# Transformer trunk with Strassen-style feed-forward blocks, top-k attention and gated mixing

A Trainium2 kernel in Tile, and a series of changes to it. Each change is traced through the code, then its result is given.

`tile_trunk` keeps the residual stream `H` in SBUF and runs four `ffn` blocks, `mixer_a` and `mixer_b` on it. `WeightStream` loads weight pieces ahead of use in the order of `PLAN`, splits each into a high and a low float32r part, and hands them to TensorE, which sums three products per block (`mul3`) in PSUM banks of the tags "acc" and "aux", four each. In `ffn`, `two_pairs` computes gate and up columns by seven products that accumulate in the banks `A`, `B` and `C`, with copies taken between products. Every `ffn` opens its own SBUF pool `fp`, from which the stream also draws some weight tiles through `W.spool`. Tile supplies the semaphores from reads and writes of tiles, and `tc.manual_schedule()` keeps the instructions in the order written.

## The inputs

The reference program's inputs, by name, type and shape:

~~~text
x: float32 [1, 512, 1024]
norm_g: float32 [2, 3, 1024]
final_g: float32 [1024]
ffn_w_in: float32 [2, 2, 1024, 5632]
ffn_w_out: float32 [2, 2, 2816, 1024]
rel_table: float32 [32, 8]
a_w_in: float32 [1, 1024, 3656]
a_w_out: float32 [1, 1024, 1024]
b_w_in: float32 [1, 1024, 6144]
b_b_in: float32 [1, 6144]
b_ln_g: float32 [1, 3072]
b_ln_b: float32 [1, 3072]
b_w_sp: float32 [1, 8, 128, 128]
b_b_sp: float32 [1, 8, 128]
b_w_out: float32 [1, 3072, 1024]
c_w_pw1: float32 [0, 1024, 2048]
c_b_pw1: float32 [0, 2048]
c_w_dw: float32 [0, 31, 1024]
c_b_dw: float32 [0, 1024]
c_ln_g: float32 [0, 1024]
c_ln_b: float32 [0, 1024]
c_w_pw2: float32 [0, 1024, 1024]
c_b_pw2: float32 [0, 1024]
d_w_in: float32 [0, 1024, 4608]
d_w_out: float32 [0, 512, 1024]
~~~

## The kernel

This version passes the check below. Parts that the changes do not touch are left out, as marked.

~~~python
import itertools
import math
from contextlib import ExitStack
import numpy as np
import concourse.bass as bass
import concourse.tile as tile
from concourse import mybir
from concourse.masks import make_identity
from concourse._compat import with_exitstack
F32 = mybir.dt.float32
F32R = mybir.dt.float32r
I32 = mybir.dt.int32
AF = mybir.ActivationFunctionType
ALU = mybir.AluOpType
PSUM = bass.MemoryType.PSUM
P = 128
D = 1024
S = 512
KD = D // P
NT = S // P
DFF = 2816
EPS = 1e-6
HEADS = 8
IDX_HEADS = 8
IDX_DIM = 64
TOPK = 128
BUCKETS = 32
MAX_DIST = 2048
BH = 3072
NBH = BH // P
GROUPS = 8
GT = NBH // GROUPS
MAGIC = float(0x5F3759DF)
NOT_CAUSAL = -3.0e38
TAKEN = -3.3e38
MASKED = -3.0e38
LOAD = 8
HALF = S // 2
CHUNKS = (3, 4, 3)
FFN_PLAN = "PPPP" + "SSS" + "P" * 8 + "SSSS" + "P" * 8 + "SSS" + "P" * 6
PLAN = FFN_PLAN + "P" * 37 + FFN_PLAN + FFN_PLAN + "P" * 72 + FFN_PLAN + "P" * 6
N_LOADS = sum(4 if k == "S" else 1 for k in PLAN)
N_PIECES = N_LOADS * LOAD
TBW = 640
class WeightStream:
    RINGS = {"raw": 4, "r22": 1, "w": 3, "x": 2}
    FORMS = 7
# ... lines 48 to 69 left out
    def _free(self, ring, below):
        used, n = self.used[ring], self.RINGS[ring]
        return len(used) < n or used[-n] < below
    def _load_to(self, n, between=None):
        while self.loaded < min(n, N_LOADS):
# ... lines 75 to 78 left out
            if ring == "r22":
                t = self.spool.tile([P, LOAD * P], F32, tag="r22", bufs=1, name=f"raw{i}")
            else:
                t = self.pool.tile([P, LOAD * P], F32, tag="raw", bufs=4, name=f"raw{i}")
# ... lines 83 to 92 left out
    def _parts(self, u, ring):
        pool = self.pool if ring == "w" else self.spool
        hi = pool.tile([P, LOAD * P], F32R, tag=ring + "hi", bufs=self.RINGS[ring], name=f"whi{u}")
        lo = pool.tile([P, LOAD * P], F32R, tag=ring + "lo", bufs=self.RINGS[ring], name=f"wlo{u}")
        self.used[ring].append(u)
        self.conv[u] = (hi, lo)
        return hi, lo
    def _split(self, src, hi, lo, s=slice(0, LOAD * P)):
        self.nc.scalar.activation(hi[:, s], src[:, s], AF.Copy)
        self.lo_engine.tensor_tensor(lo[:, s], src[:, s], hi[:, s].bitcast(F32), op=ALU.subtract)
    def start(self, between):
        self._load_to(1, between)
    def first_half(self):
        hi, lo = self._parts(0, "w")
        self._split(self.raw[0], hi, lo, slice(0, LOAD // 2 * P))
        self.converted = 1
    def _source(self, i, f):
# ... lines 110 to 113 left out
        if f == 1:
            self.sum = self.spool.tile([P, LOAD * P], F32, tag="wsum", bufs=1, name=f"wsum{i}")
# ... lines 116 to 153 left out
    def _next(self):
        self.current += 1
        u = self.current
        if u:
            self._convert_to(u + 1 + min(4, u + 1))
        assert self.converted > u
        return u
    def take(self, *specs):
        if self.at == LOAD:
            u, self.at = self._next(), 0
            assert self.units[u][0] == "P"
        if self.current == 0 and self.at == LOAD // 2:
            self._split(self.raw[0], *self.conv[0], slice(LOAD // 2 * P, LOAD * P))
            self._convert_to(2)
        s = slice(self.at * P, (self.at + len(specs)) * P)
        self.at += len(specs)
        assert self.at <= LOAD
# ... lines 171 to 173 left out
    def form(self, f, specs):
        assert self.at == LOAD
        u = self._next()
        assert self.units[u][0] == "F" and self.units[u][2] == f
        if f == 0:
            self.specs += specs
        return self.conv[u]
    def background_until(self, done):
        while not done():
            self.background.pop(0)()
@with_exitstack
def tile_trunk(ctx: ExitStack, tc, specs_out, xT, wst, gT, rel, onehot, bu, bv, lng, lnb, wspT, bsp, out):
    nc = tc.nc
    const = ctx.enter_context(tc.tile_pool(name="const", bufs=1))
    wpool = ctx.enter_context(tc.tile_pool(name="wpool", bufs=1))
    small = ctx.enter_context(tc.tile_pool(name="small", bufs=1))
    psum = ctx.enter_context(tc.tile_pool(name="psum", bufs=1, space=PSUM))
    dram = ctx.enter_context(tc.tile_pool(name="dram", bufs=1, space=bass.MemoryType.DRAM))
    ctx.enter_context(tc.manual_schedule())
    counter = [0]
    def uname(s):
        counter[0] += 1
        return f"{s}_{counter[0]}"
    def pad(pool, size):
        pool.tile([P, size // 4], F32, name=uname("pad"))
    W = WeightStream(nc, wpool, wst)
    mm = nc.tensor.matmul
    def bank(tag="acc"):
        return psum.tile([P, 512], F32, tag=tag, bufs=4, name=uname(tag))
    H = [const.tile([P, S], F32, name=f"h{j}") for j in range(KD)]
    pad(const, 480)
    XH = [const.tile([P, S], F32R, name=f"xh{j}") for j in range(KD)]
    XL = [const.tile([P, S], F32R, name=f"xl{j}") for j in range(KD)]
    pad(const, 32)
    pad(small, 32)
    g_sb = const.tile([P, 7, KD], F32, name="g_sb")
    nc.gpsimd.dma_start(g_sb, gT)
# ... lines 211 to 215 left out
    ident = const.tile([P, P], F32, name="ident")
    make_identity(nc, ident)
    ones = const.tile([P, P], F32, name="ones")
    nc.vector.memset(ones, 1.0)
    ones_r = const.tile([P, P], F32R, name="ones_r")
    nc.scalar.activation(ones_r, ones, AF.Copy)
    def rsqrt(v, shape):
        i = small.tile(shape, I32, tag=f"s0_{shape[1]}", bufs=1, name=uname("nwi"))
        t = small.tile(shape, F32, tag=f"s1_{shape[1]}", bufs=1, name=uname("nwt"))
        y = small.tile(shape, F32, tag=f"nwy{shape[1]}", bufs=1, name=uname("nwy"))
        nc.vector.tensor_scalar(i, v.bitcast(I32), 1, None, op0=ALU.logical_shift_right)
        nc.vector.tensor_scalar(y.bitcast(I32), i, -1.0, MAGIC, op0=ALU.mult, op1=ALU.add)
        for _ in range(3):
            nc.vector.tensor_tensor(t, y, y, op=ALU.mult)
            nc.vector.scalar_tensor_tensor(t, t, -0.5, v, op0=ALU.mult, op1=ALU.mult)
            nc.vector.scalar_tensor_tensor(y, t, 1.5, y, op0=ALU.add, op1=ALU.mult)
        return y
    acc = [None]
    def weigh(j, norm):
        g = g_sb[:, norm, j:j + 1]
        nc.scalar.activation(XH[j], H[j], AF.Copy, scale=g)
        nc.vector.scalar_tensor_tensor(XL[j], H[j], g, XH[j].bitcast(F32), op0=ALU.mult, op1=ALU.subtract)
    def square(j, s=slice(0, S), adder=nc.vector):
        if j == 0:
            if s.start == 0:
                acc[0] = small.tile([P, S], F32, tag="acc", bufs=1, name=uname("sqacc"))
            nc.scalar.activation(acc[0][:, s], H[j][:, s], AF.Square)
        else:
            sq = small.tile([P, S], F32, tag="s0_512", bufs=1, name=uname("sq"))
            nc.scalar.activation(sq[:, s], H[j][:, s], AF.Square)
            adder.tensor_tensor(acc[0][:, s], acc[0][:, s], sq[:, s], op=ALU.add)
    def prepare(j, norm):
        weigh(j, norm)
        square(j)
    def token_scale(tag="aux"):
        ah = small.tile([P, S], F32R, tag="s0_512", bufs=1, name=uname("ah"))
        al = small.tile([P, S], F32R, tag="s1_512", bufs=1, name=uname("al"))
        nc.scalar.activation(ah, acc[0], AF.Copy)
        nc.vector.tensor_tensor(al, acc[0], ah.bitcast(F32), op=ALU.subtract)
        ps = bank(tag)
        mm(ps, ones_r, ah, start=True, stop=False)
        mm(ps, ones_r, al, start=False, stop=True)
        v = small.tile([P, S], F32, tag="ms", bufs=1, name=uname("ms"))
        nc.vector.tensor_scalar(v, ps, 1.0 / D, EPS, op0=ALU.mult, op1=ALU.add)
        return rsqrt(v, [P, S])
    def as_columns(rb):
        ps = bank("aux")
        for t in range(NT):
            nc.tensor.transpose(ps[:, t * P:(t + 1) * P], rb[:, t * P:(t + 1) * P], ident)
        c = small.tile([P, NT], F32, tag="rcol", bufs=1, name=uname("rcol"))
        nc.vector.tensor_copy(c, ps.rearrange("p (t q) -> p t q", q=P)[:, :, 0])
        return c
    def mul3(ps, w, x, first, last, **kw):
        (wh, wl), (xh, xl) = w, x
        mm(ps, wh, xh, start=first, stop=False, **kw)
        mm(ps, wh, xl, start=False, stop=False, **kw)
        mm(ps, wl, xh, start=False, stop=last, **kw)
    def x_parts(k):
        return XH[k], XL[k]
    def group(banks, cols, K, spec, parts=x_parts, hooks={}, stop=True):
        for k in range(K):
            for ps, c in zip(banks, cols):
                mul3(ps, W.take(spec(k, c)), parts(k), k == 0, stop and k == K - 1)
            if k in hooks:
                hooks[k]()
        if K in hooks:
            hooks[K]()
    def single(ps, c, K, spec, parts=x_parts):
        for k in range(K):
            mul3(ps, W.take(spec(k, c)), parts(k), k == 0, k == K - 1)
    def split(src, hi, lo):
        nc.scalar.activation(hi, src, AF.Copy)
        nc.vector.tensor_tensor(lo, src, hi.bitcast(F32), op=ALU.subtract)
    def scale_columns(ps):
        for t in range(NT):
            mm(ps[:, t:t + 1], acc[0][:, t * P:(t + 1) * P], ones[:, :1], start=True, stop=True)
        v = small.tile([P, NT], F32, tag="vcol", bufs=1, name=uname("vcol"))
        nc.vector.tensor_scalar(v, ps[:, :NT], 1.0 / D, EPS, op0=ALU.mult, op1=ALU.add)
        return rsqrt(v, [P, NT])
    def scale_rows(rc, ps):
        for t in range(NT):
            mm(ps[:, t * P:(t + 1) * P], rc[:, t:t + 1].broadcast_to([P, P]), ident, start=True, stop=True)
        rb = small.tile([P, S], F32, tag="nwy512", bufs=1, name=uname("rb"))
        rh = small.tile([P, S], F32, tag="ms", bufs=1, name=uname("rh"))
        nc.scalar.activation(rb, ps, AF.Copy)
        nc.scalar.activation(rh, ps, AF.Copy, scale=0.5)
        return rb, rh
    def ffn(layer, which, norm, finish, begin=None, hooks=None, parts=1):
        NJ = DFF // P
        KP = KD // 2
        n1, n2 = slice(0, HALF), slice(HALF, S)
        with tc.tile_pool(name=uname("ffn"), bufs=1) as fp:
            W.spool = fp
            pad(fp, 352 if begin else 448)
            TH = [fp.tile([P, 4, HALF], F32R, name=uname("th")) for _ in range(KP)]
            TL = [fp.tile([P, 4, HALF], F32R, name=uname("tl")) for _ in range(KP)]
            def gate_tile():
                return fp.tile([P, 2, S], F32, tag="gate", bufs=2, name=uname("gate"))
            def y_tiles():
                return (fp.tile([P, 2, S], F32R, tag="yh", bufs=4, name=uname("yh")),
                        fp.tile([P, 2, S], F32R, tag="yl", bufs=4, name=uname("yl")))
            spare = y_tiles()
            pad(fp, 256)
            if begin:
                begin(spare)
            def sums(kp):
                xg, t = gate_tile(), gate_tile()
                for i in range(2):
                    k = 2 * kp + i
                    nc.scalar.activation(xg[:, i], H[k], AF.Copy, scale=g_sb[:, norm, k:k + 1])
                tt = nc.gpsimd.tensor_tensor
                tt(t[:, 0, n1], xg[:, 0, n2], xg[:, 0, n1], op=ALU.subtract)
                tt(t[:, 0, n2], xg[:, 1, n2], xg[:, 0, n2], op=ALU.subtract)
                tt(t[:, 1, n1], xg[:, 1, n2], t[:, 0, n1], op=ALU.subtract)
                tt(t[:, 1, n2], xg[:, 1, n1], t[:, 1, n1], op=ALU.subtract)
                split(t.rearrange("p a b -> p (a b)"), TH[kp].rearrange("p a b -> p (a b)"),
                      TL[kp].rearrange("p a b -> p (a b)"))
            def right(f, kp):
                if f in (0, 3, 5):
                    k, s = ((2 * kp, n1), (2 * kp + 1, n1), (2 * kp + 1, n2))[(0, 3, 5).index(f)]
                    return XH[k][:, s], XL[k][:, s]
                i = {1: 0, 4: 1, 2: 2, 6: 3}[f]
                return TH[kp][:, i], TL[kp][:, i]
            def spec_in(k, c):
                return ("ffn_w_in", (layer, which), k * P, [(0, c * P, P)])
            def spec_pairs(pair):
                return [spec_in(2 * kp + odd, col + pair + p)
                        for odd, col in ((0, 0), (0, NJ), (1, NJ), (1, 0)) for p in range(2) for kp in range(KP)]
            R, Y, later = {}, [], []
            def as_y(g):
                yh, yl = y_tiles()
                flat = "p a b -> p (a b)"
                nc.scalar.activation(yh.rearrange(flat), g.rearrange(flat), AF.Copy)
                later.append(lambda: nc.vector.tensor_tensor(yl.rearrange(flat), g.rearrange(flat),
                                                             yh.rearrange(flat).bitcast(F32), op=ALU.subtract))
                Y.append((yh, yl))
            def step():
                for _ in range(min(1, len(later))):
                    later.pop(0)()
            def flush():
                while later:
                    later.pop(0)()
            def plain_pairs(banks, g):
                for i in range(2):
                    nc.vector.tensor_tensor(g[:, i], banks[2 * i], R["b"], op=ALU.mult)
                nc.scalar.activation(g, g, AF.Silu)
                def up():
                    for i in range(2):
                        nc.vector.tensor_tensor(g[:, i], g[:, i], banks[2 * i + 1], op=ALU.mult)
                later.append(up)
                later.append(lambda: as_y(g))
            def two_pairs(pair, tag, between=()):
                A, B, C = bank(tag), bank(tag), bank(tag)
# ... lines 369 to 371 left out
                def product(f, ps, first, last):
                    wh, wl = W.form(f, specs)
                    for p in range(2):
                        for kp in range(KP):
                            s = slice((p * KP + kp) * P, (p * KP + kp + 1) * P)
                            mul3(ps[:, p * HALF:(p + 1) * HALF], (wh[:, s], wl[:, s]), right(f, kp),
                                 first and kp == 0 and p == 0, last and kp == KP - 1, skip_group_check=True)
                def copy(name, ps):
                    copies[name] = fp.tile([P, S], F32, tag=name, bufs=1, name=uname(name))
                    nc.scalar.activation(copies[name], ps, AF.Copy)
                def halves(x):
                    return x.rearrange("p (q n) -> p q n", n=HALF)
                between = list(between)
                def tick():
                    if between:
                        between.pop(0)()
                    step()
                product(0, A, True, True)
                copy("m1", A)
                tick()
                product(1, C, True, True)
                copy("m5", C)
                tick()
                product(2, A, False, True)
                copy("u2", A)
                tick()
                product(3, B, True, True)
                nc.vector.tensor_tensor(g[:, :, n1], halves(B), halves(copies["m1"]), op=ALU.add)
                tick()
                product(4, A, False, True)
                copy("u3", A)
                nc.gpsimd.tensor_tensor(copies["u3"], copies["u3"], copies["m5"], op=ALU.add)
                tick()
                product(5, C, False, True)
                nc.vector.tensor_tensor(g[:, :, n2], halves(C), halves(copies["u2"]), op=ALU.add)
                nc.gpsimd.tensor_tensor(g, g, R["b"].unsqueeze(1).broadcast_to([P, 2, S]), op=ALU.mult)
                tick()
                product(6, A, False, True)
                flush()
                def up():
                    nc.vector.tensor_tensor(g[:, :, n1], g[:, :, n1], halves(A), op=ALU.mult)
                    nc.vector.tensor_tensor(g[:, :, n2], g[:, :, n2], halves(copies["u3"]), op=ALU.mult)
                later.append(lambda: nc.scalar.activation(g, g, AF.Silu))
                later.append(up)
                later.append(lambda: as_y(g))
            def scale():
                R["ps"] = R.get("ps") or bank("aux")
                R["c"] = scale_columns(R["ps"])
            def spread():
                R["b"], R["h"] = scale_rows(R["c"], R["ps"])
            banks = [bank() for _ in range(4)]
            group(banks, [0, NJ, 1, NJ + 1], KD, spec_in,
                  hooks={k: lambda k=k: (hooks[k]() if hooks else None, k == 3 and not hooks and scale(),
                                         k == 5 and not hooks and spread(), k % 2 and sums(k // 2))
                         for k in range(KD)})
            g0 = gate_tile()
            if hooks:
                R["ps"] = bank("aux")
            done, n_dp = 0, 0
            for ci, dps in enumerate(CHUNKS):
                p0, Y[:] = done, []
                done += 2 * dps
                if ci == 0:
                    done += 2
                for i in range(dps):
                    pair = 2 + 2 * n_dp
                    between = ()
                    if n_dp == 0:
                        between = [scale, spread, lambda: plain_pairs(banks, g0)]
                        between = between if hooks else between[2:]
                    two_pairs(pair, "acc" if n_dp % 2 else "aux", between)
                    n_dp += 1
                flush()
                n_k = done - p0
                tag0 = "acc" if n_dp % 2 else "aux"
                tag1 = "aux" if n_dp % 2 else "acc"
                def spec_out(k, c, p0=p0):
                    return ("ffn_w_out", (layer, which), (p0 + k) * P, [(0, c * P, P)])
                end = ci == len(CHUNKS) - 1
                if end:
                    W.spool = None
                n = S // (parts if end else 1)
                for at in range(0, S, n):
                    s = slice(at, at + n)
                    def y_parts(k):
                        return Y[k // 2][0][:, k % 2, s], Y[k // 2][1][:, k % 2, s]
                    def add(j, ps):
                        t = gate_tile()[:, 0]
                        nc.vector.tensor_tensor(t[:, s], ps[:, s], R["h"][:, s], op=ALU.mult)
                        nc.vector.tensor_tensor(H[j][:, s], H[j][:, s], t[:, s], op=ALU.add)
                        if end:
                            finish(j, s)
                    first = [bank(tag0) for _ in range(4)]
                    group([ps[:, s] for ps in first], range(4), n_k, spec_out, y_parts)
                    for j in range(4):
                        add(j, first[j])
                    for j in range(4, KD):
                        ps = bank(tag1)
                        single(ps[:, s], j, n_k, spec_out, y_parts)
                        add(j, ps)
    def load_table(oh_sb):
        rel_sb = bp.tile([BUCKETS, HEADS], F32, name="rel_sb")
        nc.gpsimd.dma_start(rel_sb, rel)
        nc.gpsimd.dma_start(oh_sb, onehot)
        return rel_sb, oh_sb
    def bias_rows(rel_sb, oh_sb, oh):
        rows = bp.tile([HEADS, TBW], F32, name="rows")
        rh = bp.tile([BUCKETS, HEADS], F32R, name="rh")
        rl = bp.tile([BUCKETS, HEADS], F32R, name="rl")
        nc.scalar.activation(oh, oh_sb, AF.Copy)
        split(rel_sb, rh, rl)
        for s in (slice(0, TBW // 2), slice(TBW // 2, TBW)):
            ps = bank("aux")
            mm(ps[:HEADS, :TBW // 2], rh, oh[:, s], start=True, stop=False)
            mm(ps[:HEADS, :TBW // 2], rl, oh[:, s], start=False, stop=True)
            nc.vector.tensor_copy(rows[:, s], ps[:HEADS, :TBW // 2])
        d = dram.tile([HEADS, P, TBW], F32, name="dist")
        nc.gpsimd.dma_start(d, rows.unsqueeze(1).broadcast_to([HEADS, P, TBW]))
        return d
    def mixer_a(dist, next_norm):
# ... lines 492 to 494 left out
        def spec_a(k, c):
            if c == "kw":
                return ("a_w_in", (0,), k * P, [(0, KI0, IDX_DIM), (IDX_DIM, WI0, IDX_HEADS)])
            return ("a_w_in", (0,), k * P, [(0, c, P)])
        with ExitStack() as stack:
            ap = stack.enter_context(tc.tile_pool(name="mixa", bufs=1))
            V = [ap.tile([P, D], F32, name=f"v{t}") for t in range(NT)]
            score = {b: ap.tile([P, (b + 1) * P], F32, name=f"score{b}") for b in range(1, NT)}
            pad(ap, 352)
            rq = ap.tile([P, NT], F32, name="rq")
            caus = ap.tile([P, P], F32, name="caus")
# ... lines 506 to 509 left out
            R = {}
            def scale():
                R["b"] = token_scale("acc")
            kw = bank()
            pq = [bank("aux") for _ in range(4)]
            group([kw] + pq, ["kw"] + [QI0 + P * i for i in range(4)], KD, spec_a, hooks={1: scale})
            rb = R["b"]
            QK = {}
            def projections(heads, tag):
                for h in heads:
                    for which in range(2):
                        ps = bank(tag)
                        for k in range(KD):
                            mul3(ps, W.take(spec_a(k, which * D + h * P)), x_parts(k), k == 0, k == KD - 1)
                            yield
                        t = ap.tile([P, S], F32, tag="qk", bufs=12, name=uname("qk"))
                        if which:
                            nc.vector.tensor_tensor(t, ps, rb, op=ALU.mult)
                        else:
                            nc.scalar.activation(t, ps, AF.Copy)
                        QK[h, which] = t
            def max8(b, m):
                m[0] = ap.tile([P, 8], F32, tag="m8", bufs=4, name=uname("m8"))
                nc.vector.max(m[0], score[b])
            def replace8(b, m):
                nc.vector.match_replace(out=score[b], in_to_replace=m[0], in_values=score[b], imm_value=TAKEN)
            def to_mask(b):
                nc.vector.tensor_scalar(score[b], score[b], (TAKEN + NOT_CAUSAL) / 2, MASKED,
                                        op0=ALU.is_gt, op1=ALU.mult)
                mask[b] = score[b]
            def top_k(b):
                m = [None]
                return [lambda: max8(b, m), lambda: replace8(b, m)] * (TOPK // 8) + [lambda: to_mask(b)]
            def interleave(a, b):
                pairs = [f for ab in zip(a, b) for f in ab]
                n = min(len(a), len(b))
                return pairs + a[n:] + b[n:]
            with tc.tile_pool(name="mixai", bufs=1) as ip:
                ki = ip.tile([P, S], F32, name="ki")
                kh = ip.tile([P, S], F32R, name="kh")
                kl = ip.tile([P, S], F32R, name="kl")
                wiT = ip.tile([IDX_DIM + IDX_HEADS, S], F32, name="wiT")
                wi = ip.tile([P, NT, IDX_HEADS], F32, name="wi")
                lo, hi = slice(0, IDX_DIM), slice(IDX_DIM, P)
                wr = slice(IDX_DIM, IDX_DIM + IDX_HEADS)
                nc.vector.tensor_copy(wiT[wr], kw[wr])
                nc.vector.tensor_tensor(ki[lo], kw[lo], rb[lo], op=ALU.mult)
                nc.scalar.activation(ki[hi], ki[lo], AF.Copy)
                split(ki, kh, kl)
                pad(ip, 128)
                qs = []
                for h in range(IDX_HEADS):
                    a, b = (lo, hi) if h % 2 == 0 else (hi, lo)
                    t = ip.tile([P, S], F32R, name=f"qs{h}")
                    nc.scalar.activation(t[a], pq[h // 2][a], AF.Copy)
# ... lines 565 to 567 left out
                for i, _ in enumerate(projections(range(1), "acc")):
                    if i != KD:
                        continue
                    rc = R["c"] = as_columns(rb)
                    nc.vector.tensor_scalar(rq, rc, P ** -0.5, None, op0=ALU.mult)
                    pw = bank("aux")
                    for t in range(NT):
                        nc.tensor.transpose(pw[:, t * IDX_HEADS:(t + 1) * IDX_HEADS], wiT[wr, t * P:(t + 1) * P],
                                            ident[wr, wr])
                    for t in range(NT):
                        nc.vector.tensor_scalar(wi[:, t], pw[:, t * IDX_HEADS:(t + 1) * IDX_HEADS], rc[:, t:t + 1],
                                                rc[:, t:t + 1], op0=ALU.mult, op1=ALU.mult)
                    w = wi.rearrange("p t h -> p (t h)")
                    nc.vector.tensor_scalar(w, w, IDX_HEADS ** -0.5, None, op0=ALU.mult)
                def score_one(b, h):
# ... lines 583 to 588 left out
                    rl = ip.tile([P, S], F32, tag="rl", bufs=3, name=uname("rl"))
# ... lines 590 to 619 left out
            vp = stack.enter_context(tc.tile_pool(name="mixav", bufs=1))
            pad(vp, 352)
            O = {}
            first = []
            def spec_o(k, c):
                return ("a_w_out", (0,), k * P, [(0, c * P, P)])
            def out_first():
                first.extend(bank() for _ in range(4))
                for k in range(HEADS - 1):
                    while k not in O:
                        yield
                    for j in range(3):
                        mul3(first[j], W.take(spec_o(k, j)), O[k], k == 0, False)
                        yield
            fill = itertools.chain(projections(range(4, HEADS), "acc"), out_first())
            def filler(n):
                for _ in range(n):
                    next(fill, None)
            prob, tb, turned = {}, {}, {}
            def load_bias(h):
                t = vp.tile([P, S], F32, tag="tb", bufs=3, name=uname("tb"))
                nc.gpsimd.dma_start(t, bass.AP(tensor=dist.tensor, offset=dist.offset + h * P * TBW + P - 1,
                                               ap=[[TBW - 1, P], [1, S]]))
                tb[h] = t
            def logits(h, b):
# ... lines 645 to 647 left out
                lg = vp.tile([P, S], F32, tag="lg", bufs=2, name=uname("lg"))
                pr = vp.tile([P, S], F32, tag="pr", bufs=5, name=uname("pr"))
                st = vp.tile([P, 4], F32, tag="st", bufs=5, name=uname("st"))
# ... lines 651 to 658 left out
            def normalize(h, b):
                n = (b + 1) * P
                pr, st = prob[h, b]
                nc.vector.reciprocal(st[:, 3:4], st[:, 2:3])
                nc.vector.tensor_scalar(pr[:, :n], pr[:, :n], st[:, 3:4], None, op0=ALU.mult)
            def turn(h, b):
                n = (b + 1) * P
                pr, _ = prob.pop((h, b))
                ps = bank("aux")
                for j in range(b + 1):
                    nc.tensor.transpose(ps[:, j * P:(j + 1) * P], pr[:, j * P:(j + 1) * P], ident)
                pT = vp.tile([P, S], F32, tag="pT", bufs=2, name=uname("pT"))
                nc.scalar.activation(pT[:, :n], ps[:, :n], AF.Copy)
                turned[h, b] = pT
            po = [None]
            def values(h, b):
                if b == 0:
                    po[0] = first[3] if first else bank()
                pT = turned.pop((h, b))
                for j in range(b + 1):
                    mm(po[0][:, b * P:(b + 1) * P], V[j][:, h * P:(h + 1) * P], pT[:, j * P:(j + 1) * P],
                       start=j == 0, stop=j == b)
                if b == NT - 1:
                    oh = vp.tile([P, S], F32R, name=f"oh{h}")
                    ol = vp.tile([P, S], F32R, name=f"ol{h}")
                    split(po[0], oh, ol)
                    O[h] = (oh, ol)
# ... lines 686 to 707 left out
            def finish(j, ps):
                nc.vector.tensor_tensor(H[j], ps, H[j], op=ALU.add)
                prepare(j, next_norm)
# ... lines 711 to 723 left out
    def mixer_b(next_norm):
        with tc.tile_pool(name="mixb", bufs=1) as bp:
            V = [bp.tile([P, BH], F32, name=f"bv{t}") for t in range(NT)]
            wT = bp.tile([P, GROUPS, P], F32, name="wT")
            wsum = bp.tile([P, GROUPS, P], F32, name="wsum")
            bs = bp.tile([P, GROUPS, P], F32, name="bs")
            bu_sb = bp.tile([P, NBH], F32, name="bu_sb")
            lng_sb = bp.tile([P, NBH], F32, name="lng_sb")
            lnb_sb = bp.tile([P, NBH], F32, name="lnb_sb")
            stats = bp.tile([P, NT, 6, 6], F32, name="stats")
            mv = bp.tile([P, NT, 2], F32, name="mv")
            ve = bp.tile([P, NT], F32, name="ve")
            pad(bp, 96)
            R = {}
            with tc.tile_pool(name="mixbv", bufs=1) as vp:
                bias = vp.tile([P, BH], F32, name="bias")
# ... lines 740 to 748 left out
                for c in range(6):
                    tag = "aux" if c % 2 else "acc"
                    banks = [bank(tag) for _ in range(NT)]
                    for k in range(KD):
# ... lines 753 to 762 left out
                        if c == 1 and k == 3:
                            for g2 in range(2):
                                ps = bank("acc")
                                mm(ps, ones, wT.rearrange("p g t -> p (g t)")[:, g2 * 512:(g2 + 1) * 512],
                                   start=True, stop=True)
                                nc.scalar.activation(wsum.rearrange("p g t -> p (g t)")[:, g2 * 512:(g2 + 1) * 512],
                                                     ps, AF.Copy)
                    for t in range(NT):
                        z = vp.tile([P, 512], F32, tag="z", bufs=2, name=uname("z"))
                        sl = slice(c * 512, (c + 1) * 512)
                        nc.vector.scalar_tensor_tensor(z, banks[t], R["c"][:, t:t + 1], bias[:, sl],
                                                       op0=ALU.mult, op1=ALU.add)
# ... lines 775 to 777 left out
            for t in range(NT):
                nc.vector.bn_aggr(mv[:, t, :], stats[:, t].rearrange("p c s -> p (c s)"))
            nc.vector.tensor_scalar(ve, mv[:, :, 1], EPS, None, op0=ALU.add)
            rs = rsqrt(ve, [P, NT])
            normed = [0]
            def normalize(c, t):
                v = V[t][:, c * 512:(c + 1) * 512]
                nc.vector.tensor_scalar(v, v, mv[:, t, 0:1], rs[:, t:t + 1], op0=ALU.subtract, op1=ALU.mult)
                normed[0] += 1
            W.background += [lambda c=c, t=t: normalize(c, t) for c in range(6) for t in range(NT)]
            CH = 8
            with tc.tile_pool(name="mixbu", bufs=1) as up:
                Y = {}
                def u_part(d):
                    ps = bank("acc")
                    single(ps, d, KD, lambda k, c: ("b_w_in", (0,), k * P, [(0, c * P, P)]))
                    u = up.tile([P, S], F32, tag="u", bufs=3, name=uname("u"))
                    nc.vector.tensor_tensor(u, ps, rb, op=ALU.mult)
                    nc.scalar.activation(u, u, AF.Gelu_apprx_tanh, bias=bu_sb[:, d:d + 1])
                    return u
                def gated(d, u):
                    g = d // GT
                    W.background_until(lambda: normed[0] >= NT * (d // 4 + 1))
                    ps = bank("aux")
                    for t in range(NT):
                        mm(ps[:, t * P:(t + 1) * P], V[t][:, d * P:(d + 1) * P], wT[:, g, :], start=True, stop=True)
                    t1 = up.tile([P, P], F32, tag="t1", bufs=2, name=uname("t1"))
                    nc.vector.scalar_tensor_tensor(t1, wsum[:, g, :], lnb_sb[:, d:d + 1], bs[:, g, :],
                                                   op0=ALU.mult, op1=ALU.add)
                    y = up.tile([P, NT, P], F32, tag="y", bufs=1, name=uname("y"))
# ... lines 808 to 812 left out
                    yh = up.tile([P, S], F32R, tag="byh", bufs=CH + 1, name=uname("byh"))
                    yl = up.tile([P, S], F32R, tag="byl", bufs=CH + 1, name=uname("byl"))
                    split(yf, yh, yl)
                    Y[d] = (yh, yl)
                def out_part(ch):
                    d0 = ch * CH
                    last = d0 + CH == NBH
                    def spec(k, c):
                        return ("b_w_out", (0,), (d0 + k) * P, [(0, c * P, P)])
                    banks = {j: bank("acc") for j in range(4)} if last else {}
                    if last:
                        group(banks.values(), range(4), CH, spec, lambda k: Y[d0 + k])
                    for j in range(KD):
                        if j not in banks:
                            banks[j] = bank("aux" if last else "acc")
                            single(banks[j], j, CH, spec, lambda k: Y[d0 + k])
                        nc.vector.tensor_tensor(H[j], banks[j], H[j], op=ALU.add)
                        if last:
                            prepare(j, next_norm)
                u, lag = {}, 2
                for d in range(NBH + lag):
                    if d < NBH:
                        u[d] = u_part(d)
                    if d >= lag:
                        gated(d - lag, u.pop(d - lag))
                    if d > lag and (d - lag) % CH == 0:
                        out_part((d - lag) // CH - 1)
                out_part(NBH // CH - 1)
    def into(norm):
        return lambda j, s: prepare(j, norm)
    def behind(k):
        if k + 1 < KD:
            weigh(k + 1, 0)
        square(k, adder=nc.gpsimd)
        if k == 3:
            dist.append(bias_rows(*table))
    W.first_half()
    weigh(0, 0)
    with tc.tile_pool(name="bias", bufs=1) as bp:
        table, dist = [], []
        def begin(spare):
            oh, oh_sb = (t.rearrange("p a b -> p (a b)")[:BUCKETS, :TBW] for t in spare)
            table.extend(load_table(oh_sb.bitcast(F32)))
            table.append(oh)
        ffn(0, 0, 0, into(1), begin, {k: lambda k=k: behind(k) for k in range(KD)})
    mixer_a(dist[0], 2)
    ffn(0, 1, 2, into(3))
# ... lines 860 to 864 left out
    def finish(j, s):
        if j < KD - 1:
            square(j, s)
        else:
            if not sq:
                sq.append(small.tile([P, S], F32, tag="s1_512", bufs=1, name="last_sq"))
            nc.scalar.activation(sq[0][:, s], H[j][:, s], AF.Square)
        nc.scalar.activation(H[j][:, s], H[j][:, s], AF.Copy, scale=g_sb[:, 6, j:j + 1])
        if s.start and j in (4, 5):
            (norm_scale if j == 4 else norm_rest)(slice(0, s.start), False)
    R = {}
    def norm_scale(s, end):
        sums = [bank("aux") for _ in range(nt)]
        for part in (acc[0], sq[0]):
            for t in range(nt):
                at = s.start + t * P
                mm(sums[t][:, :1], part[:, at:at + P], ones[:, :1], start=part is not sq[0], stop=part is sq[0])
        v = small.tile([P, nt], F32, tag="v", bufs=1, name=uname("v"))
        for t in range(nt):
            nc.vector.tensor_scalar(v[:, t:t + 1], sums[t][:, :1], 1.0 / D, EPS, op0=ALU.mult, op1=ALU.add)
        R["c"] = rsqrt(v, [P, nt])
    def norm_rest(s, end):
        rc = R["c"]
        ps = bank("aux")
        for t in range(nt):
            at = s.start + t * P
            mm(ps[:, at:at + P], rc[:, t:t + 1].broadcast_to([P, P]), ident, start=True, stop=True)
        rb = small.tile([P, S], F32, tag="nwy512", bufs=1, name=uname("last_rb"))
        nc.scalar.activation(rb[:, s], ps[:, s], AF.Copy)
        for j in range(KD):
            o = H[j][:, s]
            if end and j not in (0, 3, 6):
                nc.vector.tensor_tensor(o, o, ps[:, s], op=ALU.mult)
            else:
                nc.gpsimd.tensor_tensor(o, o, rb[:, s], op=ALU.mult)
            queue = nc.gpsimd if not end else nc.sync if j % 2 else nc.scalar
            queue.dma_start(out[j, :, s], o)
    ffn(1, 1, 5, finish, parts=parts)
    tail = slice(S - S // parts, S)
    norm_scale(tail, True)
    norm_rest(tail, True)
    assert len(W.specs) == N_PIECES
    specs_out += W.specs
def _buckets():
    m = np.arange(TBW)
    d = np.maximum(S - 1 - m, 0)
    half = BUCKETS // 2
    df = np.maximum(d, 1).astype(np.float32)
    large = half + (np.log(df / np.float32(half)) / np.float32(math.log(MAX_DIST / half))
                    * np.float32(BUCKETS - half)).astype(np.int32)
    b = np.where(d < half, d, np.minimum(large, BUCKETS - 1))
    return (np.arange(BUCKETS)[:, None] == b[None, :]).astype(np.float32)
def kernel(**inputs):
    import concourse.bacc as bacc
# ... lines 919 to 934 left out
    }
    nc = bacc.Bacc("TRN2", target_bir_lowering=False, num_devices=1)
    aps = [nc.dram_tensor(f"in_{n}", v.shape, mybir.dt.from_np(v.dtype), kind="ExternalInput").ap()
           for n, v in arrays.items()]
    out = nc.dram_tensor("out_0", (KD, P, S), F32, kind="ExternalOutput").ap()
# ... lines 940 to 951 left out
~~~

## The check

Each version is built for the chip and then run in the instruction-level simulator with its race detector on. The run must end, and the outputs must be finite and agree with the reference within bounds. A version can fail by a data race (a PSUM bank conflict among them), a semaphore race, a deadlock, NaN or inf, wrong values, a read of memory that it has not written, or a refusal by the build. The simulator fills memory that was never written with NaN and refuses most reads of bytes that still belong to an earlier tile. Tile gives a tile its slot at its first write; tiles of one tag take their slots in the order in which the code first writes them, while other ready work may be reordered; a deadlock over slots is found when the kernel is built.

## Change 1, to the kernel above

~~~diff
--- before.py
+++ after.py
@@ -265,11 +265,11 @@
         c = small.tile([P, NT], F32, tag="rcol", bufs=1, name=uname("rcol"))
         nc.vector.tensor_copy(c, ps.rearrange("p (t q) -> p t q", q=P)[:, :, 0])
         return c
-    def mul3(ps, w, x, first, last, **kw):
+    def mul3(ps, w, x, first, last):
         (wh, wl), (xh, xl) = w, x
-        mm(ps, wh, xh, start=first, stop=False, **kw)
-        mm(ps, wh, xl, start=False, stop=False, **kw)
-        mm(ps, wl, xh, start=False, stop=last, **kw)
+        mm(ps, wh, xh, start=first, stop=False)
+        mm(ps, wh, xl, start=False, stop=False)
+        mm(ps, wl, xh, start=False, stop=last)
     def x_parts(k):
         return XH[k], XL[k]
     def group(banks, cols, K, spec, parts=x_parts, hooks={}, stop=True):
@@ -306,7 +306,6 @@
         n1, n2 = slice(0, HALF), slice(HALF, S)
         with tc.tile_pool(name=uname("ffn"), bufs=1) as fp:
             W.spool = fp
-            pad(fp, 352 if begin else 448)
             TH = [fp.tile([P, 4, HALF], F32R, name=uname("th")) for _ in range(KP)]
             TL = [fp.tile([P, 4, HALF], F32R, name=uname("tl")) for _ in range(KP)]
             def gate_tile():
@@ -314,10 +313,8 @@
             def y_tiles():
                 return (fp.tile([P, 2, S], F32R, tag="yh", bufs=4, name=uname("yh")),
                         fp.tile([P, 2, S], F32R, tag="yl", bufs=4, name=uname("yl")))
-            spare = y_tiles()
-            pad(fp, 256)
             if begin:
-                begin(spare)
+                begin(y_tiles())
             def sums(kp):
                 xg, t = gate_tile(), gate_tile()
                 for i in range(2):
@@ -375,7 +372,7 @@
                         for kp in range(KP):
                             s = slice((p * KP + kp) * P, (p * KP + kp + 1) * P)
                             mul3(ps[:, p * HALF:(p + 1) * HALF], (wh[:, s], wl[:, s]), right(f, kp),
-                                 first and kp == 0 and p == 0, last and kp == KP - 1, skip_group_check=True)
+                                 first and kp == 0, last and kp == KP - 1)
                 def copy(name, ps):
                     copies[name] = fp.tile([P, S], F32, tag=name, bufs=1, name=uname(name))
                     nc.scalar.activation(copies[name], ps, AF.Copy)
@@ -469,6 +466,7 @@
                         ps = bank(tag1)
                         single(ps[:, s], j, n_k, spec_out, y_parts)
                         add(j, ps)
+            W.spool = None
     def load_table(oh_sb):
         rel_sb = bp.tile([BUCKETS, HEADS], F32, name="rel_sb")
         nc.gpsimd.dma_start(rel_sb, rel)
@@ -870,8 +868,8 @@
                 sq.append(small.tile([P, S], F32, tag="s1_512", bufs=1, name="last_sq"))
             nc.scalar.activation(sq[0][:, s], H[j][:, s], AF.Square)
         nc.scalar.activation(H[j][:, s], H[j][:, s], AF.Copy, scale=g_sb[:, 6, j:j + 1])
-        if s.start and j in (4, 5):
-            (norm_scale if j == 4 else norm_rest)(slice(0, s.start), False)
+        if s.start and j < 2:
+            (norm_scale if j == 0 else norm_rest)(slice(0, s.start), False)
     R = {}
     def norm_scale(s, end):
         sums = [bank("aux") for _ in range(nt)]
~~~

The change drops `skip_group_check` from `mul3`, raises the start flag for each half in `product`, removes pads and unused spare tiles, clears `W.spool` again after the chunks, and moves the first-half norm to `j < 2`. Two things are to be checked: whether both halves of `A` keep their written-bits until `product(2)`, and whether `norm_scale` finds free "aux" slots at `j == 0`.

`product(0, A, True, True)` fills columns 0 to 255 of `A` with `p` 0 and columns 256 to 511 with `p` 1. Under `first and kp == 0` each half begins with a start flag. The Trainium skill's page "PSUM — Partial Sum Buffer" says that a start clears the written-bits of the whole 2 KiB bank, so the second start also clears those of columns 0 to 255. `product(2, A, False, True)` then overwrites these columns of `A` instead of adding to them: one fault.

At the final outputs `n_dp` is 10, so `tag0` is "aux" and `first` holds all four slots. In the second pass `add(0, first[0])` frees one. `finish(0, s)` calls `norm_scale`, whose 256 columns in steps of `P` need two banks. `sums[0]` takes the free slot. The first matmul into `sums[1]` waits for `add(1, first[1])` to read its bank. That read stands on VectorE behind the `tensor_scalar` calls on `sums`, which wait for the matmul.

The circle is closed. Slots are settled during the build, so it stops there, before any sum is spoiled.

Verdict: it deadlocks.

Result: the version deadlocked.

~~~text
DeadlockException: Deadlock detected!
Tile aux_1409_18824 (needed by I-18826, InstMatmult from kernel.py::879) is waiting for a slot of tag 'aux' of pool 'psum' (bufs=4); all of that tag's slots are held by aux_1404_18731, aux_1405_18732, aux_1406_18733, aux_1408_18823.
If the tiles on a line above must be live at the same time, raise bufs= for their tag or give some of them another tag.
  line 939, in kernel: with tile.TileContext(nc) as tc:
~~~

## Change 2, to the kernel above

~~~diff
--- before.py
+++ after.py
@@ -286,13 +286,15 @@
     def split(src, hi, lo):
         nc.scalar.activation(hi, src, AF.Copy)
         nc.vector.tensor_tensor(lo, src, hi.bitcast(F32), op=ALU.subtract)
-    def scale_columns(ps):
+    def scale_columns():
+        ps = bank("aux")
         for t in range(NT):
             mm(ps[:, t:t + 1], acc[0][:, t * P:(t + 1) * P], ones[:, :1], start=True, stop=True)
         v = small.tile([P, NT], F32, tag="vcol", bufs=1, name=uname("vcol"))
         nc.vector.tensor_scalar(v, ps[:, :NT], 1.0 / D, EPS, op0=ALU.mult, op1=ALU.add)
         return rsqrt(v, [P, NT])
-    def scale_rows(rc, ps):
+    def scale_rows(rc):
+        ps = bank("aux")
         for t in range(NT):
             mm(ps[:, t * P:(t + 1) * P], rc[:, t:t + 1].broadcast_to([P, P]), ident, start=True, stop=True)
         rb = small.tile([P, S], F32, tag="nwy512", bufs=1, name=uname("rb"))
@@ -306,7 +308,6 @@
         n1, n2 = slice(0, HALF), slice(HALF, S)
         with tc.tile_pool(name=uname("ffn"), bufs=1) as fp:
             W.spool = fp
-            pad(fp, 352 if begin else 448)
             TH = [fp.tile([P, 4, HALF], F32R, name=uname("th")) for _ in range(KP)]
             TL = [fp.tile([P, 4, HALF], F32R, name=uname("tl")) for _ in range(KP)]
             def gate_tile():
@@ -314,10 +315,8 @@
             def y_tiles():
                 return (fp.tile([P, 2, S], F32R, tag="yh", bufs=4, name=uname("yh")),
                         fp.tile([P, 2, S], F32R, tag="yl", bufs=4, name=uname("yl")))
-            spare = y_tiles()
-            pad(fp, 256)
             if begin:
-                begin(spare)
+                begin(y_tiles())
             def sums(kp):
                 xg, t = gate_tile(), gate_tile()
                 for i in range(2):
@@ -375,7 +374,7 @@
                         for kp in range(KP):
                             s = slice((p * KP + kp) * P, (p * KP + kp + 1) * P)
                             mul3(ps[:, p * HALF:(p + 1) * HALF], (wh[:, s], wl[:, s]), right(f, kp),
-                                 first and kp == 0 and p == 0, last and kp == KP - 1, skip_group_check=True)
+                                 first and kp == 0, last and kp == KP - 1)
                 def copy(name, ps):
                     copies[name] = fp.tile([P, S], F32, tag=name, bufs=1, name=uname(name))
                     nc.scalar.activation(copies[name], ps, AF.Copy)
@@ -415,18 +414,15 @@
                 later.append(up)
                 later.append(lambda: as_y(g))
             def scale():
-                R["ps"] = R.get("ps") or bank("aux")
-                R["c"] = scale_columns(R["ps"])
+                R["c"] = scale_columns()
             def spread():
-                R["b"], R["h"] = scale_rows(R["c"], R["ps"])
+                R["b"], R["h"] = scale_rows(R["c"])
             banks = [bank() for _ in range(4)]
             group(banks, [0, NJ, 1, NJ + 1], KD, spec_in,
                   hooks={k: lambda k=k: (hooks[k]() if hooks else None, k == 3 and not hooks and scale(),
                                          k == 5 and not hooks and spread(), k % 2 and sums(k // 2))
                          for k in range(KD)})
             g0 = gate_tile()
-            if hooks:
-                R["ps"] = bank("aux")
             done, n_dp = 0, 0
             for ci, dps in enumerate(CHUNKS):
                 p0, Y[:] = done, []
@@ -448,8 +444,6 @@
                 def spec_out(k, c, p0=p0):
                     return ("ffn_w_out", (layer, which), (p0 + k) * P, [(0, c * P, P)])
                 end = ci == len(CHUNKS) - 1
-                if end:
-                    W.spool = None
                 n = S // (parts if end else 1)
                 for at in range(0, S, n):
                     s = slice(at, at + n)
@@ -469,6 +463,7 @@
                         ps = bank(tag1)
                         single(ps[:, s], j, n_k, spec_out, y_parts)
                         add(j, ps)
+            W.spool = None
     def load_table(oh_sb):
         rel_sb = bp.tile([BUCKETS, HEADS], F32, name="rel_sb")
         nc.gpsimd.dma_start(rel_sb, rel)
@@ -870,8 +865,8 @@
                 sq.append(small.tile([P, S], F32, tag="s1_512", bufs=1, name="last_sq"))
             nc.scalar.activation(sq[0][:, s], H[j][:, s], AF.Square)
         nc.scalar.activation(H[j][:, s], H[j][:, s], AF.Copy, scale=g_sb[:, 6, j:j + 1])
-        if s.start and j in (4, 5):
-            (norm_scale if j == 4 else norm_rest)(slice(0, s.start), False)
+        if s.start and j < 2:
+            (norm_scale if j == 0 else norm_rest)(slice(0, s.start), False)
     R = {}
     def norm_scale(s, end):
         sums = [bank("aux") for _ in range(nt)]
~~~

The change gives `scale_columns` and `scale_rows` their own banks, raises the start flag per half, removes pads and unused spare tiles, clears `W.spool` later, and moves the first-half norm to `j < 2`. Two things are to be checked: whether `norm_scale` finds free "aux" slots at `j == 0`, and whether both halves of `A` keep their written-bits until `product(2)`.

At the final outputs of the fourth `ffn`, `n_dp` is 10, so `first` holds all four "aux" slots. At `j == 0` of the second pass only `first[0]` has been read, and `norm_scale` wants two banks before `add(1, first[1])`: a fault. At `product(0, A, True, True)` the start at `p` 1 clears the whole bank's bits, so `product(2, A, False, True)` overwrites columns 0 to 255: another, felt once matmuls run.

What decides comes earlier in the build, where the third `ffn` follows the second. `W.spool` is still `fp` during the last six "P" units. Three "w" and four "raw" slots carry the loader past "PPPP" into the first "S", and its "r22" tile lands in `fp`, which then closes.

The third `ffn` reuses those bytes: `sums(0)` waits for "r22" to be read. The conversions that read it follow `sums(0)` on ScalarE, and so does the split of the fourth "P" piece. That piece and three of "S" hold all four "raw" slots, so the next "S" cannot load. The circle is closed.

Verdict: it deadlocks.

Result: the version deadlocked.

~~~text
DeadlockException: Deadlock detected!
Tile raw177_9231 (needed by I-9232, InstDMACopy from kernel.py::85) is waiting for a slot of tag 'raw' of pool 'wpool' (bufs=4); all of that tag's slots are held by raw172_9048, raw173_9087, raw174_9126, raw176_9191.
If the tiles on a line above must be live at the same time, raise bufs= for their tag or give some of them another tag.
  line 936, in kernel: with tile.TileContext(nc) as tc:
~~~

## Change 3, to the kernel above

~~~diff
--- before.py
+++ after.py
@@ -265,11 +265,11 @@
         c = small.tile([P, NT], F32, tag="rcol", bufs=1, name=uname("rcol"))
         nc.vector.tensor_copy(c, ps.rearrange("p (t q) -> p t q", q=P)[:, :, 0])
         return c
-    def mul3(ps, w, x, first, last, **kw):
+    def mul3(ps, w, x, first, last):
         (wh, wl), (xh, xl) = w, x
-        mm(ps, wh, xh, start=first, stop=False, **kw)
-        mm(ps, wh, xl, start=False, stop=False, **kw)
-        mm(ps, wl, xh, start=False, stop=last, **kw)
+        mm(ps, wh, xh, start=first, stop=False)
+        mm(ps, wh, xl, start=False, stop=False)
+        mm(ps, wl, xh, start=False, stop=last)
     def x_parts(k):
         return XH[k], XL[k]
     def group(banks, cols, K, spec, parts=x_parts, hooks={}, stop=True):
@@ -286,13 +286,15 @@
     def split(src, hi, lo):
         nc.scalar.activation(hi, src, AF.Copy)
         nc.vector.tensor_tensor(lo, src, hi.bitcast(F32), op=ALU.subtract)
-    def scale_columns(ps):
+    def scale_columns():
+        ps = bank("aux")
         for t in range(NT):
             mm(ps[:, t:t + 1], acc[0][:, t * P:(t + 1) * P], ones[:, :1], start=True, stop=True)
         v = small.tile([P, NT], F32, tag="vcol", bufs=1, name=uname("vcol"))
         nc.vector.tensor_scalar(v, ps[:, :NT], 1.0 / D, EPS, op0=ALU.mult, op1=ALU.add)
         return rsqrt(v, [P, NT])
-    def scale_rows(rc, ps):
+    def scale_rows(rc):
+        ps = bank("aux")
         for t in range(NT):
             mm(ps[:, t * P:(t + 1) * P], rc[:, t:t + 1].broadcast_to([P, P]), ident, start=True, stop=True)
         rb = small.tile([P, S], F32, tag="nwy512", bufs=1, name=uname("rb"))
@@ -306,7 +308,6 @@
         n1, n2 = slice(0, HALF), slice(HALF, S)
         with tc.tile_pool(name=uname("ffn"), bufs=1) as fp:
             W.spool = fp
-            pad(fp, 352 if begin else 448)
             TH = [fp.tile([P, 4, HALF], F32R, name=uname("th")) for _ in range(KP)]
             TL = [fp.tile([P, 4, HALF], F32R, name=uname("tl")) for _ in range(KP)]
             def gate_tile():
@@ -314,10 +315,8 @@
             def y_tiles():
                 return (fp.tile([P, 2, S], F32R, tag="yh", bufs=4, name=uname("yh")),
                         fp.tile([P, 2, S], F32R, tag="yl", bufs=4, name=uname("yl")))
-            spare = y_tiles()
-            pad(fp, 256)
             if begin:
-                begin(spare)
+                begin(y_tiles())
             def sums(kp):
                 xg, t = gate_tile(), gate_tile()
                 for i in range(2):
@@ -375,7 +374,7 @@
                         for kp in range(KP):
                             s = slice((p * KP + kp) * P, (p * KP + kp + 1) * P)
                             mul3(ps[:, p * HALF:(p + 1) * HALF], (wh[:, s], wl[:, s]), right(f, kp),
-                                 first and kp == 0 and p == 0, last and kp == KP - 1, skip_group_check=True)
+                                 first and kp == 0, last and kp == KP - 1)
                 def copy(name, ps):
                     copies[name] = fp.tile([P, S], F32, tag=name, bufs=1, name=uname(name))
                     nc.scalar.activation(copies[name], ps, AF.Copy)
@@ -415,18 +414,15 @@
                 later.append(up)
                 later.append(lambda: as_y(g))
             def scale():
-                R["ps"] = R.get("ps") or bank("aux")
-                R["c"] = scale_columns(R["ps"])
+                R["c"] = scale_columns()
             def spread():
-                R["b"], R["h"] = scale_rows(R["c"], R["ps"])
+                R["b"], R["h"] = scale_rows(R["c"])
             banks = [bank() for _ in range(4)]
             group(banks, [0, NJ, 1, NJ + 1], KD, spec_in,
                   hooks={k: lambda k=k: (hooks[k]() if hooks else None, k == 3 and not hooks and scale(),
                                          k == 5 and not hooks and spread(), k % 2 and sums(k // 2))
                          for k in range(KD)})
             g0 = gate_tile()
-            if hooks:
-                R["ps"] = bank("aux")
             done, n_dp = 0, 0
             for ci, dps in enumerate(CHUNKS):
                 p0, Y[:] = done, []
@@ -469,6 +465,7 @@
                         ps = bank(tag1)
                         single(ps[:, s], j, n_k, spec_out, y_parts)
                         add(j, ps)
+            W.spool = None
     def load_table(oh_sb):
         rel_sb = bp.tile([BUCKETS, HEADS], F32, name="rel_sb")
         nc.gpsimd.dma_start(rel_sb, rel)
@@ -870,8 +867,8 @@
                 sq.append(small.tile([P, S], F32, tag="s1_512", bufs=1, name="last_sq"))
             nc.scalar.activation(sq[0][:, s], H[j][:, s], AF.Square)
         nc.scalar.activation(H[j][:, s], H[j][:, s], AF.Copy, scale=g_sb[:, 6, j:j + 1])
-        if s.start and j in (4, 5):
-            (norm_scale if j == 4 else norm_rest)(slice(0, s.start), False)
+        if s.start and j < 2:
+            (norm_scale if j == 0 else norm_rest)(slice(0, s.start), False)
     R = {}
     def norm_scale(s, end):
         sums = [bank("aux") for _ in range(nt)]
~~~

The change drops `skip_group_check`, raises the start flag per half, gives `scale_columns` and `scale_rows` their own banks, removes pads and unused spare tiles, clears `W.spool` again at the end, and moves the first-half norm to `j < 2`. Two things are to be checked: whether both halves of `A` keep their written-bits until `product(2)`, and whether `norm_scale` finds free "aux" slots at `j == 0`.

Each `product` issues 24 matmuls, 12 per half of the bank, and `first and kp == 0` now starts both halves. The start at `p` 1 clears the written-bits of all 512 columns and sets only columns 256 to 511 again. `copy("m1", A)` still reads good data, but `product(2, A, False, True)` meets clear bits in columns 0 to 255 and overwrites them. That is a value fault, which needs running matmuls to show.

The last `ffn` writes its final outputs in two passes of 256 columns. After ten double pairs `tag0` is "aux", so `first` fills the tag's four slots. In the second pass `add(0, first[0])` empties one, and `finish(0, s)` calls `norm_scale` at once. Two blocks of `P` columns need two banks: `sums[0]` gets the empty slot, and three slots stay with `first[1]` to `first[3]`.

The matmul into `sums[1]` waits for `add(1, first[1])`. VectorE reaches that only after the `tensor_scalar` on each of `sums`, and these need the matmul. The build meets this circle first, while giving out slots.

Verdict: it deadlocks.

Result: the version deadlocked.

~~~text
DeadlockException: Deadlock detected!
Tile aux_1413_18828 (needed by I-18830, InstMatmult from kernel.py::878) is waiting for a slot of tag 'aux' of pool 'psum' (bufs=4); all of that tag's slots are held by aux_1408_18735, aux_1409_18736, aux_1410_18737, aux_1412_18827.
If the tiles on a line above must be live at the same time, raise bufs= for their tag or give some of them another tag.
  line 938, in kernel: with tile.TileContext(nc) as tc:
~~~

## Change 4, to the kernel above

~~~diff
--- before.py
+++ after.py
@@ -306,7 +306,6 @@
         n1, n2 = slice(0, HALF), slice(HALF, S)
         with tc.tile_pool(name=uname("ffn"), bufs=1) as fp:
             W.spool = fp
-            pad(fp, 352 if begin else 448)
             TH = [fp.tile([P, 4, HALF], F32R, name=uname("th")) for _ in range(KP)]
             TL = [fp.tile([P, 4, HALF], F32R, name=uname("tl")) for _ in range(KP)]
             def gate_tile():
@@ -314,10 +313,8 @@
             def y_tiles():
                 return (fp.tile([P, 2, S], F32R, tag="yh", bufs=4, name=uname("yh")),
                         fp.tile([P, 2, S], F32R, tag="yl", bufs=4, name=uname("yl")))
-            spare = y_tiles()
-            pad(fp, 256)
             if begin:
-                begin(spare)
+                begin(y_tiles())
             def sums(kp):
                 xg, t = gate_tile(), gate_tile()
                 for i in range(2):
~~~

The change removes the two pads from the `ffn` pool and calls `y_tiles()` for spare tiles only when `begin` is given. Two things are to be checked: whether each `fp` tile at its new address is first written only after the last access to earlier tiles on those bytes, and whether the "yh" and "yl" slots lent to `begin` are released before `as_y` needs them.

The pads, and without `begin` the spare pair, are tiles that nothing writes; dropping them only moves the addresses inside `fp`. Bytes under `fp` belonged to pools closed before it opened, and the readers of their tiles stand earlier in the code than any write to `fp`. Weight tiles drawn from `fp` need the same: `W.spool = None` comes while the last form is current, and `_convert_to(u + 1 + min(4, u + 1))` has then reached at most four of the six remaining "P" units. All six are read before `fp` closes. Every wait for bytes points backwards.

`begin` borrows one "yh" and one "yl" slot of four. In `bias_rows`, called by `behind` at `k == 3`, one activation reads `oh_sb` and four matmuls read `oh`. The first chunk calls `as_y` four times, once for `plain_pairs` and three times for `two_pairs`, all after the group of eight `k` steps. The fourth call takes the borrowed slots, whose readers all come earlier. Four pairs then serve `n_k` of 8.

Verdict: it passes the check.

Result: the version passed the check.

## Change 5, to the kernel above

~~~diff
--- before.py
+++ after.py
@@ -386,13 +386,13 @@
                     if between:
                         between.pop(0)()
                     step()
-                product(0, A, True, True)
+                product(0, A, True, False)
                 copy("m1", A)
                 tick()
-                product(1, C, True, True)
+                product(1, C, True, False)
                 copy("m5", C)
                 tick()
-                product(2, A, False, True)
+                product(2, A, False, False)
                 copy("u2", A)
                 tick()
                 product(3, B, True, True)
~~~

The change passes `last` as False to products 0, 1 and 2 in `two_pairs`, so their final matmuls no longer carry the stop flag. Two things are to be checked: whether `copy` may read `A` and `C` with complete sums while their groups are open, and whether the later products on `A` and `C` still accumulate onto those sums and close the groups.

Each `product` issues 24 matmuls, and `last and kp == KP - 1` puts the stop flag on two, the final one of each half. Products 0, 1 and 2 now carry none. `copy` reads all 512 columns of its bank, and Tile makes that activation wait for the matmuls that wrote them, whatever their flags. The Trainium skill's page "PSUM — Partial Sum Buffer" allows a synchronised read in mid-group and reports that the last-matmul flag has no observable effect. `m1`, `m5` and `u2` therefore hold complete sums.

`A` is started once, at `p` 0 and `kp` 0 of `product(0, A, True, False)`; columns 256 to 511 are first written onto clear bits. All 512 columns then have their bits set. `product(2, A, False, False)` waits for the copy's read and adds, and `product(4, A, False, True)` adds and stops. `C` is started by product 1 and stopped by `product(5, C, False, True)`. Each tile is 2 KiB, a bank of its own, so the start on `B` clears nothing of theirs. `skip_group_check=True` stays on every matmul of `product`.

Verdict: it passes the check.

Result: the version passed the check.

## Change 6, to the kernel above

~~~diff
--- before.py
+++ after.py
@@ -398,7 +398,7 @@
                 product(3, B, True, True)
                 nc.vector.tensor_tensor(g[:, :, n1], halves(B), halves(copies["m1"]), op=ALU.add)
                 tick()
-                product(4, A, False, True)
+                product(4, A, False, False)
                 copy("u3", A)
                 nc.gpsimd.tensor_tensor(copies["u3"], copies["u3"], copies["m5"], op=ALU.add)
                 tick()
~~~

The change passes `last` as False to `product(4, A, ...)`, so its final matmuls no longer carry the stop flag and `product(6, A, ...)` supplies the next one. Two things are to be checked: whether `copy("u3", A)` may read complete sums while the group on `A` is open, and whether `product(6)` writes `A` only after that read and accumulates onto the same sums.

`product(4, A, False, False)` still issues its 24 matmuls onto `A`; only the two at `kp == KP - 1` lose the stop flag. `copy("u3", A)` reads the full tile on ScalarE, and Tile makes it wait for those matmuls because they write what it reads. The stop flag neither moves data nor changes a written-bit, the hardware allows a synchronised read in mid-group, and `skip_group_check=True` stays on every matmul of `product`. `copies["u3"]` thus gets the sum of products 0, 2 and 4 before GpSimd adds `m5`.

Between that read and `product(6, A, False, True)` stands only `product(5, C, False, True)` on PE for this pair, in a different bank. Product 6 writes the bytes that the copy reads, so its first matmul waits for the copy. No start flag touches the bank of `A` between product 0 and product 6, so the bits of all 512 columns are still set and product 6 adds to the same sums. It carries the stop for both halves. `up` reads `halves(A)` only after that product, with four products summed, and multiplies the left half of each pair by it.

Verdict: it passes the check.

Result: the version passed the check.
